# A change to a kernel

A Trainium2 kernel in raw Bass. Each change is traced through the code before it is run; then its result is given, and at the end why.

## The inputs

From the reference program:

~~~python
D_MODEL = 1024
BATCH = 1
SEQ = 256
DEPTH = 2
CHUNK = 64
MEM_LEN = 256
Q_BLOCK = 128
N_MIXERS = 2
DA_HEADS = 6
DA_HEAD_DIM = 64
DA_WIDTH = DA_HEADS * 2 * DA_HEAD_DIM
HG_HEADS = 6
HG_KEY_DIM = 128
HG_VAL_DIM = 128
HG_KEY_WIDTH = HG_HEADS * HG_KEY_DIM
HG_VAL_WIDTH = HG_HEADS * HG_VAL_DIM
MEM_HEADS = 4
MEM_HEAD_DIM = 64
MEM_WIDTH = MEM_HEADS * MEM_HEAD_DIM
MIX_WIDTH = DA_WIDTH + MEM_WIDTH
D_FF_DENSE = 2816
N_EXPERTS = 8
TOP_K = 2
D_FF_EXPERT = 3584
EPS = 1e-6
MASK_VALUE = -1e30
N_A = (DEPTH + 1) // 2
N_B = DEPTH // 2
F32 = jnp.float32
DEPTH_2 = 1
D_MIX = D_MODEL
GLA_HEADS = 4
GLA_DV = (D_MIX // 2) // GLA_HEADS
GLA_DK = GLA_DV // 2
GLA_GATE_RANK = 16
GLA_TAU = 16.0
GLA_CHUNK = 64
MOBA_HEADS = 8
MOBA_HD = (D_MIX - GLA_HEADS * GLA_DV) // MOBA_HEADS
MOBA_BLOCK = 256
MOBA_TOPK = 3
MOBA_QCHUNK = 8
REL_BUCKETS = 32
REL_MAX_DIST = 128
D_FF = 4 * D_MODEL
N_ADA = 6
GLA_QK_W = GLA_HEADS * GLA_DK
GLA_V_W = GLA_HEADS * GLA_DV
D_IN = sum(IN_WIDTHS)
def setup_inputs(seed=0):
    out = dict(first_inputs(seed))
    for name, value in second_inputs(seed + 1).items():
        if name != "x":
            out[name + "_2"] = value
    return out
def setup_inputs(seed=0):
    import zlib
    import numpy as np
    out = dict(_drawn_inputs(seed))
    spreads = {}
    factors = {'a_lam_k1': 3.059,
     'a_lam_q2': 3.217,
     'a_subln': 6.119,
     'a_mem_norm': 8.0,
     'b_norm_mix': 4.196,
     'b_out_norm': 8.0,
     'b_mem_norm': 8.0,
     'dense_norm': 4.298,
     'b_gla_gate_2': 3.188,
     'g_gla_out_2': 3.45,
     'moe_norm': 8.0}
    for name, (base, spread) in spreads.items():
        noise = np.random.default_rng([zlib.crc32(name.encode()), seed]).standard_normal(out[name].shape)
        drawn = base * np.exp(spread * noise) if base else spread * noise
        out[name] = __import__('jax').numpy.asarray(drawn.astype(out[name].dtype))
    for name, factor in factors.items():
        out[name] = (out[name] * factor).astype(out[name].dtype)
    return out
~~~

## The kernel

This version passes the check below. Parts that the changes do not touch are left out, as marked.

~~~python
from contextlib import ExitStack
import numpy as np
import concourse.bass as bass
from concourse import mybir
F32 = mybir.dt.float32
F32R = mybir.dt.float32r
BF16 = mybir.dt.bfloat16
I32 = mybir.dt.int32
U32 = mybir.dt.uint32
ALU = mybir.AluOpType
ACT = mybir.ActivationFunctionType
AX = mybir.AxisListType
P = 128
SEQ = 256
TILES = SEQ // P
D = 1024
# ... lines 17 to 88 left out
        at = (TILES - 1 - tile) * SEQ
# ... lines 90 to 120 left out
def program(nc, A, consts, buckets, out, semaphores, numbers, known, stages, capacity):
# ... lines 122 to 128 left out
    def at(*label):
        if known is None:
            return semaphore("prep_dry"), 1
        name, n = known[label]
        return semaphore(name), n
    with ctx:
# ... lines 135 to 143 left out
        hT_hi, hT_lo = hT[:, 0], hT[:, 1]
        con = sb("con", [P, C_CON])
        mix = sb("mix", [P, TILES, D])
# ... lines 147 to 224 left out
        bank = [ctx.enter_context(nc.psum_tensor(f"bank{i}", [P, 512], F32)) for i in range(8)]
# ... lines 226 to 228 left out
        rel_rows = nc.dram_tensor("rel_rows", (2 * MOBA_PAIRS, 2 * SEQ), F32, kind="Internal").ap()
# ... lines 230 to 321 left out
        class Item:
            def __init__(self, n, tag, kind, q, k, probs, mixed, turned, v, dv, first, own, turn_in=None, values=None):
# ... lines 324 to 327 left out
                self.values = self.scores[0] if values is None else bank[values[0]][:, values[1]:values[1] + SEQ]
# ... lines 329 to 389 left out
                        lambda m, t: kvl[:, t, 256 + (2 * i + m) * 64:256 + (2 * i + m + 1) * 64], 64, 768 + i * P, (2 * i, 2 * i + 1))
        b_items = [b_mem_item(i) for i in range(MEM_PAIRS)]
        M0 = 3 * 512 + GLA_RANK
        moba_qT, moba_kT = (ada[:, 1 + i, :].rearrange("p (i s) -> p i s", i=MOBA_PAIRS) for i in range(2))
        MOBA_SEEN = (P, SEQ)
# ... lines 395 to 401 stand in the diff
            return moba_late[:, i % 2, m, :]
# ... lines 403 to 408 stand in the diff
            return proj2[:, t, M0 + 1024 + (2 * i + m) * 64:M0 + 1024 + (2 * i + m + 1) * 64]
        LEVELS = 7
        class Decayed:
            def __init__(self, tag, groups, per, place, keys, v, apart=None):
# ... lines 413 to 445 left out
            def rows(self, h):
                n = P // self.per
                return slice((h % self.per) * n, (h % self.per + 1) * n)
# ... lines 449 to 495 left out
        gla = Decayed("gla", GLA_HEADS // 2, 2, work2, proj2[:, 0, 0:512],
                      lambda h, t: proj2[:, t, 512 + h * P:512 + (h + 1) * P],
                      ([mix[:, 0, 0:256], mix[:, 1, 0:256]], proj2[:, 1, 0:512]))
# ... lines 499 to 520 left out
        taken = [taken_a, kv[:, :, :, :].rearrange("p z t n -> p z (t n)")]
# ... lines 522 to 620 left out
        def _(sp):
# ... lines 622 to 636 left out
            def load_pieces(g, pieces):
# ... lines 638 to 641 left out
                for n, src in enumerate(pieces):
                    sp.dma_start(dst[:, :, 256 * n:256 * n + 256], src).then_inc(ring.landed[g % RING], 16)
# ... lines 644 to 753 left out
        def _(pool):
# ... lines 755 to 757 left out
            def load_gain():
                n = uses[0]
                name = GAINS[n]
                src = A[name]
                if len(src.shape) == 2:
                    src = src[0]
                if n >= 2:
                    pool.wait_ge(*at("gain used", n - 2))
                pool.dma_start(gain[:, n % 2, 0:src.shape[0]], src.partition_broadcast(P)).then_inc(gain_in[n % 2], 16)
# ... lines 767 to 788 left out
            if have("experts"):
# ... lines 790 to 792 left out
                for e, again in [(e, 1) for e in range(EXPERTS)] + [(LAST, 0)]:
                    pool.dma_start(y_place(e, again).rearrange("p (a d) -> p a d", a=4),
                                   y_zero[:, :].unsqueeze(1).broadcast_to([P, 4, 256])).then_inc(y_cleared, 16)
# ... lines 796 to 876 left out
            def load_bias(i):
                for m in range(2):
                    src = bass.AP(rel_rows.tensor, (2 * i + m) * 2 * SEQ, [[1, P], [P, TILES], [1, SEQ]])
                    pool.dma_start(bias_place(i)[:, m], src).then_inc(loaded[f"bias{i % 2}"], 16)
# ... lines 881 to 892 left out
                    pool.tensor_tensor(o, a, b, ALU.mult).then_inc(S("gla", "keys", level), 1)
            if have("moba"):
                for i in range(2, MOBA_PAIRS):
                    pool.wait_ge(*at("moba", "max", i - 2))
# ... lines 897 to 900 left out
        def flat(ap):
            return ap.rearrange("p a b -> p (a b)")
# ... lines 903 to 906 left out
        def _(act):
# ... lines 908 to 923 left out
            def squares(name, src, junk, ready):
                act.wait_ge(*ready)
                n = NORMS.index(name)
                act.activation(junk, src[:, 0, :], ACT.Square, accum_out=squares_of[:, n, 0:1]).then_inc(S(name, "squares"), 1)
# ... lines 928 to 937 left out
            def norm(tag, src, junk, ready):
                load_sqrt()
                act.wait_ge(*ready)
                act.activation(junk[:, 0, 0:D], src[:, 0, :], ACT.Square, accum_out=sumsq[:, 0:1]).then_inc(S(tag, "squares"), 1)
# ... lines 942 to 957 left out
            def leave(name, j, dst, normed=None):
                c, n = COLS[name][j]
                act.wait_ge(ring.used, G[name] + 2 * j + 2)
                if normed is not None and j == 0:
                    act.wait_ge(*at(normed, "scale"))
# ... lines 963 to 978 left out
            def early_turns(tag, turns, j):
                for c, (after, _, _, dst, scale) in enumerate(turns):
                    if after == j:
                        act.wait_ge(*at(tag, "turned", c))
                        src = bank[6 + c % 2][:, 0:512]
# ... lines 984 to 988 left out
                        elif c in (2, 7):
                            act.activation(flat(dst), src, ACT.Copy, scale=scale).then_inc(S(tag, "taken", c), 1)
# ... lines 991 to 993 left out
            def exponentials(it, p_free):
# ... lines 995 to 1007 left out
                e.then_inc(S(it.tag, "exp"), 1)
# ... lines 1009 to 1061 left out
            def prepare():
                act.wait_ge(*at("lam sums"))
                act.activation(neg_lam[:, 0:2], neg_lam[:, 0:2], ACT.Exp).then_inc(S("lam exp"), 1)
                act.wait_ge(*at("lb shifted"))
                act.activation(lb[:, 1, :], lb[:, 1, :], ACT.Exp).then_inc(S("lb exp"), 1)
# ... lines 1067 to 1166 left out
            if have("a_out"):
                S.stage("a_out")
                def mix_hi(n):
                    act.wait_ge(*at("mix_a", "turned", n))
                    act.activation(flat(hT_hi[:, 2 * n:2 * n + 2, :]), bank[6 + n % 2][:, :], ACT.Copy).then_inc(S("mix_a", "hi", n), 1)
# ... lines 1172 to 1285 left out
            if have("b_out"):
                S.stage("b_out")
                def mix_hi(n):
                    act.wait_ge(*at("mix_b", "turned", n))
                    act.activation(flat(hT_hi[:, 2 * n:2 * n + 2, :]), bank[6 + n % 2][:, :], ACT.Copy).then_inc(S("mix_b", "hi", n), 1)
# ... lines 1291 to 1294 left out
                for n in range(2, 4):
                    mix_hi(n)
                product("b_out", None)
            if have("route"):
# ... lines 1299 to 1314 left out
                act.activation(ratio[:, 1, :], ratio[:, 0, :], ACT.Exp).then_inc(S("route", "exp"), 1)
# ... lines 1316 to 1415 left out
            if have("ada"):
                S.stage("ada")
                load_sqrt()
                for i, (c, t) in enumerate(LAST_BLOCKS):
                    cols, junk = slice(c * 512, (c + 1) * 512), slice(i * 512, (i + 1) * 512)
# ... lines 1421 to 1428 left out
            if have("in_2"):
                S.stage("in_2")
                split_hi(ring, in2(0, 0), 0)
                for n in range(4):
                    act.wait_ge(*at("norm_2", "modulated", n))
                    act.activation(flat(hT_hi[:, 2 * n:2 * n + 2, :]), flat(modulated[:, 2 * n:2 * n + 2, :]), ACT.Copy)\
# ... lines 1435 to 1462 left out
                def moba_exp(i):
                    act.wait_ge(*at("moba", "max", i))
                    for m in range(2):
                        for t in range(TILES):
                            j, p = 2 * m + t, moba_probs(i, m, t)
                            e = act.activation(p, p, ACT.Exp, bias=top[:, i, j:j + 1], scale=-1.0, accum_out=sums[:, i, j:j + 1])
                    e.then_inc(S("moba", "exp", i), 1)
                def moba_turned_out(i):
                    act.wait_ge(*at("moba", "turned", i))
                    if i >= 2:
                        act.wait_ge(*at("moba", "values", i - 2))
                    for m in range(2):
                        c = act.activation(moba_turned(i, m), bank[MOBA_TURNS[i][m]][:, 0:SEEN], ACT.Copy)
# ... lines 1476 to 1483 stand in the diff
                split_hi(ring, in2(1, 1), 0)
                act.wait_ge(ring.used, in2(0, 1) + 1)
                act.activation(flat(gla.q), bank[0][:, :], ACT.Copy, scale=PAIR_SCALE)
                act.activation(flat(gla.k), bank[1][:, :], ACT.Copy).then_inc(block_out, 1)
# ... lines 1488 to 1510 left out
                split_hi(ring, G["out_2"], 0)
                moba_exp(3)
                moba_turned_out(2)
                for n in range(2):
# ... lines 1515 to 1526 stand in the diff
            if have("out_2"):
                S.stage("out_2")
                product("out_2", None)
            if have("ff_2"):
# ... lines 1531 to 1544 left out
                for n in range(4):
                    act.wait_ge(*at("norm_ff", "modulated", n))
                    act.activation(flat(hT_hi[:, 2 * n:2 * n + 2, :]), flat(modulated[:, 2 * n:2 * n + 2, :]), ACT.Copy)\
# ... lines 1548 to 1582 left out
        def _(dve):
            S = Signals("vector", semaphore, numbers)
            S.stage("prep")
            def f32(ap):
                return ap.bitcast(F32)
            def split_lo(R, g, rounds, n=UNIT):
# ... lines 1589 to 1593 left out
                dve.tensor_tensor(w_lo[:, g % SPLIT, 0:n], raw[:, g % RING, 0:n], f32(w_hi[:, g % SPLIT, 0:n]),
                                  ALU.subtract).then_inc(R.lo, 1)
# ... lines 1596 to 1598 left out
            def norm(tag, src, dst, n, ada_at=None):
                dve.wait_ge(*ready_for(at)[tag])
                dve.tensor_tensor_reduce(mix[:, 1, :], src[:, 1, :], src[:, 1, :], 1.0, 0.0, ALU.mult, ALU.add, sumsq[:, 1:2])\
# ... lines 1602 to 1614 left out
                for t in range(TILES):
                    h = dve.scalar_tensor_tensor(out=dst[:, t, 0:D], in0=src[:, t, :], scalar=rstd[:, t:t + 1], in1=g,
# ... lines 1617 to 1628 left out
            def squares(name, src, junk, ready):
                n = NORMS.index(name)
                dve.wait_ge(*ready)
                dve.tensor_tensor_reduce(junk, src[:, 1, :], src[:, 1, :], 1.0, 0.0, ALU.mult, ALU.add, squares_of[:, n, 1:2])\
# ... lines 1633 to 1643 left out
            def gain_lo(tag, n, gain_name, b):
                dve.wait_ge(*at(tag, "hi", n))
                for i in range(2):
                    k = 2 * n + i
                    o = dve.scalar_tensor_tensor(out=hT_lo[:, k, :], in0=bank[b][:, i * SEQ:(i + 1) * SEQ], scalar=gain_at(gain_name, k),
                                                 in1=f32(hT_hi[:, k, :]), op0=ALU.mult, op1=ALU.subtract)
                o.then_inc(S(tag, "taken", n), 1)
            def turn_split(tag):
                for n in range(4):
                    dve.wait_ge(*at(tag, "hi", n))
                    dve.tensor_tensor(flat(hT_lo[:, 2 * n:2 * n + 2, :]), bank[6 + n % 2][:, :],
                                      f32(flat(hT_hi[:, 2 * n:2 * n + 2, :])), ALU.subtract).then_inc(S(tag, "taken", n), 1)
# ... lines 1656 to 1673 left out
            def mixed(it, free):
                s0, s1 = sums[:, it.n, 0:2], sums[:, it.n, 2:4]
                dve.wait_ge(*at(it.tag, "exp"))
# ... lines 1677 to 1687 left out
            def value_out(it, behind=None):
                o = it.values[:, 0:SEQ]
                if it.kind == "diff":
                    dve.wait_ge(*at((behind or it).tag, "values"))
# ... lines 1692 to 1698 left out
                else:
                    r = sums[:, it.n, :]
                    dve.wait_ge(*at(it.tag, "exp"))
                    dve.reciprocal(r, r).then_inc(S(), 1)
                    dve.wait_ge(*S.last())
                    dve.wait_ge(*at(it.tag, "values"))
                    dve.tensor_tensor(mix[:, :, it.first:it.first + P].rearrange("p t (m d) -> p m t d", m=2),
                                      o.rearrange("p (m t d) -> p m t d", m=2, t=TILES),
                                      r.rearrange("p (m t) -> p m t", m=2).unsqueeze(3).broadcast_to([P, 2, TILES, 64]),
# ... lines 1708 to 1731 left out
            def head_scale(tag, n, column):
                g = gain_row(n, P)
                for h in range(HG_HEADS):
# ... lines 1735 to 1737 left out
                    if h % 2:
                        o.then_inc(S(tag, "normed", h // 2), 1)
# ... lines 1740 to 1766 left out
            def keep_diagonal():
# ... lines 1768 to 1770 left out
                dve.copy_predicated(hgrn.att.rearrange("p t h d -> p (t h) d"), ident.bitcast(U32).unsqueeze(1).broadcast_to([P, count, P]),
                                    hgrn.diagonal().unsqueeze(2).broadcast_to([P, count, P])).then_inc(S("hgrn", "own"), 1)
# ... lines 1773 to 1810 left out
            def dense_hidden_lo(step, p):
                for t in range(TILES):
                    dve.wait_ge(dense_loop.hid_hi, TILES * (step + p) + t + 1)
                    dve.tensor_tensor(hid_lo[:, p, :, t * P:(t + 1) * P],
                                      bank[2 * (p % 2) + t][:, 0:HID].rearrange("p (k s) -> p k s", k=2),
                                      f32(hid_hi[:, p, :, t * P:(t + 1) * P]), ALU.subtract).then_inc(dense_loop.hid_lo, 1)
# ... lines 1817 to 1889 left out
            if have("a_in"):
# ... lines 1891 to 1896 left out
                dve.tensor_tensor(lb[:, 1, :], lb_logits, lb_logits, ALU.subtract).then_inc(S("lb shifted"), 1)
                dve.wait_ge(*at("lam exp"))
                dve.tensor_tensor(neg_lam[:, 2:3], neg_lam[:, 1:2], neg_lam[:, 0:1], ALU.subtract).then_inc(S(), 1)
                dve.wait_ge(*S.last())
                dve.tensor_scalar(neg_lam[:, 2:3], neg_lam[:, 2:3], -LAM_INIT, None, ALU.add).then_inc(S(), 1)
                dve.wait_ge(*at("lb exp"))
# ... lines 1903 to 1906 left out
                dve.tensor_tensor(lb[:, 2, :], lb[:, 1, :], lb[:, 1, :], ALU.subtract).then_inc(S(), 1)
# ... lines 1908 to 1948 left out
            if have("diff"):
# ... lines 1950 to 1961 left out
                def head_scales(h0, h1):
# ... lines 1963 to 1965 left out
                    for h in range(h0, h1, 2):
# ... lines 1967 to 1970 left out
                        dve.tensor_tensor(o, o, r.unsqueeze(3).broadcast_to([P, TILES, 2, P]), ALU.mult)\
                           .then_inc(S("diff", "normed", h // 2), 1)
# ... lines 1973 to 1978 left out
                def mix_lo(n):
                    dve.wait_ge(*at("mix_a", "hi", n))
                    dve.tensor_tensor(flat(hT_lo[:, 2 * n:2 * n + 2, :]), bank[6 + n % 2][:, :],
                                      f32(flat(hT_hi[:, 2 * n:2 * n + 2, :])), ALU.subtract).then_inc(S("mix_a", "taken", n), 1)
# ... lines 1983 to 2079 left out
            if have("hgrn"):
# ... lines 2081 to 2111 left out
                for h in range(0, HG_HEADS, 2):
# ... lines 2113 to 2117 left out
                    dve.tensor_tensor(o, o, r.unsqueeze(3).broadcast_to([P, TILES, 2, P]), ALU.mult).then_inc(S("hgrn", "normed", h // 2), 1)
                S.also("mix_b")
                def mix_lo(n):
                    dve.wait_ge(*at("mix_b", "hi", n))
                    dve.tensor_tensor(flat(hT_lo[:, 2 * n:2 * n + 2, :]), bank[6 + n % 2][:, :],
                                      f32(flat(hT_hi[:, 2 * n:2 * n + 2, :])), ALU.subtract).then_inc(S("mix_b", "taken", n), 1)
# ... lines 2124 to 2132 left out
            if have("route"):
# ... lines 2134 to 2159 left out
                dve.tensor_tensor(ratio[:, 0, :], best[:, :, 1], best[:, :, 0], ALU.subtract).then_inc(S("route", "gap"), 1)
# ... lines 2161 to 2183 left out
            def route_rest():
# ... lines 2185 to 2212 left out
                dve.wait_ge(*at("route", "exp"))
# ... lines 2214 to 2218 left out
            if have("experts"):
# ... lines 2220 to 2369 left out
                for i, (c, t) in enumerate(LAST_BLOCKS):
                    cols = slice(c * 512, (c + 1) * 512)
# ... lines 2372 to 2380 left out
            if have("ada"):
# ... lines 2382 to 2394 left out
                for c in range(2):
                    cols = slice(c * 512, (c + 1) * 512)
# ... lines 2397 to 2406 left out
            def modulated_lo(tag, n):
                dve.wait_ge(*at(tag, "hi", n))
                dve.tensor_tensor(flat(hT_lo[:, 2 * n:2 * n + 2, :]), flat(modulated[:, 2 * n:2 * n + 2, :]),
                                  f32(flat(hT_hi[:, 2 * n:2 * n + 2, :])), ALU.subtract).then_inc(S(tag, "taken", n), 1)
            if have("in_2"):
# ... lines 2412 to 2432 left out
                def gate_sums():
                    dve.wait_ge(*at("gla", "soft"))
                    dve.scalar_tensor_tensor(out=gla_second, in0=gla_second, scalar=0.0, in1=gla_first, op0=ALU.min, op1=ALU.subtract)                       .then_inc(S(), 1)
# ... lines 2436 to 2442 left out
                    dve.tensor_tensor(by_chunk(gla_second), b, middle.broadcast_to(every), ALU.subtract)
                    dve.tensor_tensor(by_chunk(flat(gla.before)), end.broadcast_to(every), b, ALU.subtract).then_inc(S("gla", "sums"), 1)
# ... lines 2445 to 2448 left out
                    dve.tensor_tensor(gla_second, flat(gla.k), gla_down, ALU.mult).then_inc(S("gla", "operands"), 1)
# ... lines 2450 to 2455 left out
                def keep_chunks():
# ... lines 2457 to 2459 left out
                    mask = chunk_mask[:, :].bitcast(U32).unsqueeze(1).broadcast_to([P, 4, P])
# ... lines 2461 to 2463 left out
                def keep_halves():
# ... lines 2465 to 2467 left out
                    odd = mask[:, 0:CHUNK].unsqueeze(1).broadcast_to([P, 4, CHUNK])
# ... lines 2469 to 2472 left out
                def moba_max(i):
                    dve.wait_ge(loaded[f"bias{i % 2}"], 32 * (i // 2 + 1))
                    if i >= 2:
                        dve.wait_ge(*at("moba", "turned", i - 2))
                    dve.wait_ge(*at("moba", "scores", i))
                    for m in range(2):
                        for t in range(TILES):
                            j, n = 2 * m + t, MOBA_SEEN[t]
                            bias = bias_place(i)[:, m, t, ::-1][:, 0:n]
# ... lines 2482 to 2498 stand in the diff
                    dve.wait_ge(*S.last())
                    g = gain_row(4, GLA_W)
                    for n in range(2):
# ... lines 2502 to 2507 stand in the diff
                    dve.wait_ge(*S.last())
                    dve.tensor_scalar(sq, sq, 1.0 / P, EPS, ALU.mult, ALU.add).then_inc(S("gla", "head variance"), 1)
                def head_scales():
                    dve.wait_ge(*at("gla", "head deviation"))
                    dve.reciprocal(headsq[:, :], headsq[:, :]).then_inc(S(), 1)
                    dve.wait_ge(*S.last())
                    for t in range(TILES):
                        o = mix[:, t, 0:512].rearrange("p (h d) -> p h d", d=P)
                        r = headsq[:, t * GLA_HEADS:(t + 1) * GLA_HEADS].unsqueeze(2).broadcast_to([P, GLA_HEADS, P])
                        dve.tensor_tensor(o, o, r, ALU.mult).then_inc(S("gla", "scaled", t), 1)
                def gated_heads(t):
                    dve.wait_ge(*at("gla", "scaled", t))
                    dve.wait_ge(*at("gla", "silu", t))
# ... lines 2521 to 2528 stand in the diff
                    dve.wait_ge(ada_back[n], 16)
                split_lo(ring, in2(1, 0), 0)
                gate_row()
                split_lo(ring, in2(1, 1), 0)
# ... lines 2533 to 2537 left out
                keep_chunks()
                split_lo(ring, in2(3, 1), 0)
                keep_halves()
                split_lo(ring, in2(4, 0), 0)
# ... lines 2542 to 2561 stand in the diff
                    mix_lo(n)
            if have("out_2"):
                S.stage("out_2")
                def add_gated(j, t, ready):
                    c = slice(j * 512, (j + 1) * 512)
# ... lines 2567 to 2570 left out
                def half_squares(j):
                    dve.wait_ge(*at("out_2", "added", j, 1))
                    c = slice(j * 512, (j + 1) * 512)
# ... lines 2574 to 2584 left out
            if have("ff_2"):
# ... lines 2586 to 2616 left out
                def hidden_lo(step):
                    p = step % 2
                    for b in range(FF_BLOCKS):
                        dve.wait_ge(ff_loop.hid_hi, FF_BLOCKS * step + b + 1)
                        dve.tensor_tensor(hid2_lo[:, p, b, :], hid2[:, p, b, :], f32(hid2_hi[:, p, b, :]), ALU.subtract)\
# ... lines 2622 to 2636 left out
                for i, (t, c) in enumerate(FF_BANKS):
                    dve.wait_ge(*(at("ff_2", "bank", i) if i < 3 else (ring.used, G["ff_2"] + 4 * FF2_STEPS)))
                    cols = slice(c * 512, (c + 1) * 512)
# ... lines 2640 to 2644 left out
            if have("final"):
                S.stage("final")
                g = gain_row(5)
                def result(t, c):
                    cols = slice(c * 512, (c + 1) * 512)
# ... lines 2650 to 2664 left out
        def _(pe):
            S = Signals("tensor", semaphore, numbers)
            S.stage("prep")
            def consume(R, g, rounds, products, between=None, inner=None, halfway=None):
# ... lines 2669 to 2671 left out
                for i, (out_, terms, start, stop) in enumerate(products):
                    if i == 1 and inner is not None:
                        inner()
                    for n, (hi, lo, c, w) in enumerate(terms):
                        pe.matmul(out_, hi, w_hi[:, s, c:c + w], start=(start and n == 0), stop=False, skip_group_check=True)
                        mm = pe.matmul(out_, lo, w_hi[:, s, c:c + w], start=False, stop=False, skip_group_check=True)
# ... lines 2678 to 2681 left out
                for i, (out_, terms, start, stop) in enumerate(products):
                    for n, (hi, lo, c, w) in enumerate(terms):
                        mm = pe.matmul(out_, hi, w_lo[:, s, c:c + w], start=False, stop=(stop and n == len(terms) - 1),
                                       skip_group_check=True)
# ... lines 2686 to 2688 left out
            def consume_pairs(g, tag, pairs, outs, n, start=False, between=None):
                s = g % SPLIT
                pe.wait_ge(ring.hi, g + 1)
                for pair in pairs:
                    for label, rows_ in (("hi", hT_hi), ("taken", hT_lo)):
                        pe.wait_ge(*at(tag, label, pair))
                        for t, out_ in enumerate(outs):
                            for k in (2 * pair, 2 * pair + 1):
                                c = (k - 2 * min(pairs)) * n
                                opening = start and label == "hi" and k == 2 * pairs[0]
                                mm = pe.matmul(out_, rows_[:, k, t * P:(t + 1) * P], w_hi[:, s, c:c + n], start=opening, stop=False,
                                               skip_group_check=True)
# ... lines 2701 to 2704 left out
                for t, out_ in enumerate(outs):
                    for pair in pairs:
                        for k in (2 * pair, 2 * pair + 1):
                            c = (k - 2 * min(pairs)) * n
                            mm = pe.matmul(out_, hT_hi[:, k, t * P:(t + 1) * P], w_lo[:, s, c:c + n], start=False,
                                           stop=(not start and pair == pairs[-1] and k % 2 == 1), skip_group_check=True)
                mm.then_inc(ring.used, 1)
            def consume_rising(g, tag, h, outs, n, start, between=None, inner=None):
                s = g % SPLIT
                pe.wait_ge(ring.hi, g + 1)
                for pair in (2 * h, 2 * h + 1):
                    pe.wait_ge(*at(tag, "hi", pair))
                    for t, out_ in enumerate(outs):
                        for k in (2 * pair, 2 * pair + 1):
                            c = (k - 4 * h) * n
                            pe.matmul(out_, hT_hi[:, k, t * P:(t + 1) * P], w_hi[:, s, c:c + n], start=(start and k == 4 * h), stop=False,
                                      skip_group_check=True)
                if inner is not None:
                    inner()
                for pair in (2 * h, 2 * h + 1):
                    pe.wait_ge(*at(tag, "taken", pair))
                    for t, out_ in enumerate(outs):
                        for k in (2 * pair, 2 * pair + 1):
                            c = (k - 4 * h) * n
                            mm = pe.matmul(out_, hT_lo[:, k, t * P:(t + 1) * P], w_hi[:, s, c:c + n], start=False, stop=False,
                                           skip_group_check=True)
# ... lines 2731 to 2734 left out
                for t, out_ in enumerate(outs):
                    for k in range(4 * h, 4 * h + 4):
                        c = (k - 4 * h) * n
                        mm = pe.matmul(out_, hT_hi[:, k, t * P:(t + 1) * P], w_lo[:, s, c:c + n], start=False,
                                       stop=(not start and k == 4 * h + 3), skip_group_check=True)
# ... lines 2740 to 2760 left out
            def consume_by_bank(R, g, tag, products, between=None):
# ... lines 2762 to 2764 left out
                for i, (out_, terms, start, stop) in enumerate(products):
# ... lines 2766 to 2775 left out
                    for n, (hi, lo, c, w) in enumerate(terms):
                        mm = pe.matmul(out_, hi, w_lo[:, s, c:c + w], start=False, stop=(stop and n == len(terms) - 1),
                                       skip_group_check=True)
# ... lines 2779 to 2829 left out
            def turn_probs(it, free):
                if free is not None:
                    pe.wait_ge(*free)
                pe.wait_ge(*at(it.tag, "exp" if it.kind == "mem" else "mixed"))
# ... lines 2834 to 2836 left out
            def value_products(it, free):
# ... lines 2838 to 2843 left out
                mm.then_inc(S(it.tag, "values"), 1)
# ... lines 2845 to 2895 left out
            def seed(banks):
                for b in banks:
                    pe.matmul(bank[b][:, :], zero[:, :], con[:, 0:SEQ].bitcast(BF16), start=True, stop=False,
                              skip_group_check=True)
# ... lines 2900 to 3048 left out
            if have("a_out"):
                S.stage("a_out")
                def turn_mix(n):
                    pe.wait_ge(*(at("diff", "normed", n) if n < 3 else at("a_mem1", "out")))
                    if n >= 2:
                        pe.wait_ge(*at("mix_a", "taken", n - 2))
                    turn_pair("mix_a", mix, n, 6 + n % 2)
# ... lines 3056 to 3080 left out
            if have("b_in"):
                S.stage("b_in")
                def sum_ada(first, last):
                    for j in range(first, last):
                        quad, turn_ = j % QUADS, j // QUADS
                        mm = pe.matmul(bank[2][32 * quad:32 * quad + 32, :], one_row[:, ADA_TURNS - 1 - turn_:ADA_TURNS + 31 - turn_],
                                       work[:, j * 512:(j + 1) * 512], start=(turn_ == 0), stop=(turn_ == ADA_TURNS - 1),
                                       skip_group_check=True)
# ... lines 3089 to 3144 left out
            if have("b_out"):
                S.stage("b_out")
                def turn_mix(n):
                    pe.wait_ge(*(at("hgrn", "normed", n) if n < 3 else at("mix_b")))
                    if n >= 2:
                        pe.wait_ge(*at("mix_b", "taken", n - 2))
                    turn_backward("mix_b", mix, n, 6 + n % 2)
# ... lines 3152 to 3159 left out
            if have("route"):
                S.stage("route")
                def route_products(k0):
                    for n in range(k0 // 2, k0 // 2 + 2):
                        pe.wait_ge(*at("norm_moe", "copied", n))
                    for k in range(k0, k0 + 4):
                        mm = pe.matmul(bank[0][0:EXPERTS, 0:SEQ], w_router[:, k, :], moe_xT(k), start=(k == 0), stop=(k == KC - 1),
                                       skip_group_check=True)
# ... lines 3168 to 3312 left out
            if have("in_2"):
# ... lines 3314 to 3319 left out
                def rank_rows():
                    pe.wait_ge(loaded["wrank"], 16)
                    pe.wait_ge(*at("norm_2", "modulated", 3))
                    for k in range(KC):
                        quad = k % RANK_GROUPS
                        mm = pe.matmul(bank[4][RANK_COLS * quad:RANK_COLS * (quad + 1), 0:SEQ], w_rank[:, k, :], modulated[:, k, :],
                                       start=(k < RANK_GROUPS), stop=(k >= KC - RANK_GROUPS), skip_group_check=True)
# ... lines 3327 to 3334 left out
                def chunk_level():
                    pe.wait_ge(*at("gla", "operands"))
                    q, k = gla_heads(gla_first), gla_heads(gla_second)
                    for n, (h, t) in enumerate(gla.outs):
                        r, cols = gla.rows(h), slice(t * P, (t + 1) * P)
# ... lines 3340 to 3373 left out
                def moba_scores(i, *free):
                    for f in free:
                        pe.wait_ge(*f)
                    for t in range(TILES):
                        for m in range(2):
                            r = slice(64 * m, 64 * m + 64)
                            mm = pe.matmul(bank[MOBA_SCORES[i][m]][:, t * SEQ:t * SEQ + MOBA_SEEN[t]], moba_qT[r, i, t * P:(t + 1) * P],
# ... lines 3381 to 3387 stand in the diff
                        for j, (s, t) in enumerate(((0, 0), (0, 1), (1, 1))):
                            mm = pe.transpose(bank[MOBA_TURNS[i][m]][:, j * P:(j + 1) * P], moba_probs(i, m, t)[:, s * P:(s + 1) * P], ident)
                    mm.then_inc(S("moba", "turned", i), 1)
                def moba_values(i):
# ... lines 3392 to 3411 stand in the diff
                        gate_rows()
                    if u == 8:
                        moba_scores(0, in2_left(2), at("gla", "kept", LEVELS))
                    if u == 9:
                        moba_scores(2, in2_left(3))
                        moba_turn(0)
                    if u == 10:
                        moba_scores(3, at("moba", "probsT", 1))
                        moba_values(0)
# ... lines 3421 to 3431 stand in the diff
                    if u == 5:
                        chunk_level()
                    if u == 6:
                        half_level()
                    if u == 7:
                        cross_level()
                    if u == 8:
                        moba_scores(1, at("gla", "cross"))
                    if u == 9:
# ... lines 3441 to 3448 stand in the diff
                    if j == 5:
                        pe.wait_ge(*at("moba", "max", 2))
                    for h in range(2):
                        u = 2 * j + h + 1
                        products = [(bank[2 * (j % 2) + t][:, 0:n], columns_terms(in2_half(j, h), t, n), h == 0, h == 1) for t in range(TILES)]
# ... lines 3454 to 3462 left out
            if have("out_2"):
                S.stage("out_2")
                def turn_gla():
                    for n in range(2):
                        turn_mix(n)
                for j in range(2):
                    for part_ in range(2):
                        h = 1 - part_
                        if j == 0:
                            pe.wait_ge(*at("mix_2", "taken", 2 if part_ == 0 else 1))
                        products = [(out2_bank(j, t)[:, :], columns_terms(h, t, 512), part_ == 0, part_ == 1) for t in range(TILES)]
                        if (j, part_) == (0, 0):
                            consume_pairs(G["out_2"], "mix_2", (2, 3), [out2_bank(0, t)[:, :] for t in range(TILES)], 512, True, turn_gla)
# ... lines 3476 to 3479 left out
            if have("ff_2"):
# ... lines 3481 to 3490 left out
                def up_low(step, h):
                    g = ff_up(step, h)
                    pe.wait_ge(ring.lo, g + 1)
                    for b in range(FF_BLOCKS):
                        for k in range(4):
                            mm = pe.matmul(up_bank(step, b)[:, 0:SEQ], block_of(w_lo, g, k, b), hT_hi[:, 4 * h + k, :], start=False,
                                           stop=(h == 1 and k == 3), skip_group_check=True)
# ... lines 3498 to 3500 left out
                def up(step, h):
# ... lines 3502 to 3505 left out
                    for k in range(4):
                        for b in range(FF_BLOCKS):
                            mm = pe.matmul(up_bank(step, b)[:, :].rearrange("p (a s) -> p a s", a=2), block_of(w_hi, g, k, b),
                                           hT[:, :, 4 * h + k, :], start=(h == 0 and k == 0), stop=False, skip_group_check=True)
# ... lines 3510 to 3522 left out
                def first_up(h):
                    g = ff_up(0, h)
                    pe.wait_ge(ring.hi, g + 1)
                    for part_, label, rows_ in ((0, "hi", hT_hi), (1, "taken", hT_lo)):
                        for k in range(4):
                            if k % 2 == 0:
                                pe.wait_ge(*at("norm_ff", label, 2 * h + k // 2))
                            for b in range(FF_BLOCKS):
                                mm = pe.matmul(up_bank(0, b)[:, part_ * SEQ:(part_ + 1) * SEQ], block_of(w_hi, g, k, b),
                                               rows_[:, 4 * h + k, :], start=(part_ == 0 and h == 0 and k == 0), stop=False,
                                               skip_group_check=True)
# ... lines 3534 to 3550 left out
def build(nc, shapes, known=None, stages=STAGES, capacity=CAPACITY):
    A = {n: nc.dram_tensor(f"in_{n}", s, F32, kind="ExternalInput").ap() for n, s in shapes.items()}
# ... lines 3553 to 3569 left out
~~~

## The check

Each version is built for the chip and then run in the instruction-level simulator with its race detector on. The run must end, and the outputs must be finite and agree with the reference within bounds. A version can fail by a data race, a semaphore race, a deadlock, NaN or inf, wrong values, a read of memory that it has not written, or a refusal by the build. The simulator fills memory that was never written with NaN and refuses most reads of bytes that still belong to an earlier tile.

## Change 1, to the kernel above

~~~diff
--- before.py
+++ after.py
@@ -395,7 +395,7 @@
         MOBA_SCORES = [(4, 5), (6, 7), (2, 3), (6, 7)]
         MOBA_TURNS = [(4, 5), (6, 7), (4, 5), (6, 7)]
         MOBA_VALUES = [(4, 0), (4, SEQ), (4, 0), (6, 0)]
-        MIX2_BANKS = [0, 1, 5, 7]
+        MIX2_BANKS = [0, 1]
         def moba_probs(i, m, t):
             return proj2[:, i % 2, M0 + 512 * m + t * SEQ:M0 + 512 * m + t * SEQ + MOBA_SEEN[t]]
         def moba_turned(i, m):
@@ -403,6 +403,14 @@
         def moba_value_bank(i):
             b, c = MOBA_VALUES[i]
             return bank[b][:, c:c + SEQ]
+        def moba_early():
+            return mix[:, 0, 512:D]
+        def mixed_columns(n):
+            if n < 2:
+                return [(slice(2 * n, 2 * n + 2), bank[MIX2_BANKS[n]][:, :])]
+            if n == 2:
+                return [(slice(4, 6), moba_early())]
+            return [(slice(6 + i, 7 + i), moba_value_bank(2 + i)) for i in range(2)]
         def out2_bank(j, t):
             return bank[4 + 2 * j + t]
         def moba_v(i, m, t):
@@ -1476,8 +1484,10 @@
                     c.then_inc(S("moba", "probsT", i), 1)
                 def mix_hi(n):
                     act.wait_ge(ring.used, in2(5, 0) + (1 if n >= 2 else 2))
-                    act.wait_ge(*at("mix_2", "turned", n))
-                    act.activation(flat(hT_hi[:, 2 * n:2 * n + 2, :]), bank[MIX2_BANKS[n]][:, :], ACT.Copy).then_inc(S("mix_2", "hi", n), 1)
+                    act.wait_ge(*(at("mix_2", "turned", n) if n < 2 else at("moba", "out") if n == 2 else at("moba", "values", 3)))
+                    for k, src in mixed_columns(n):
+                        o = act.activation(flat(hT_hi[:, k, :]), src, ACT.Copy)
+                    o.then_inc(S("mix_2", "hi", n), 1)
                 split_hi(ring, in2(1, 0), 0)
                 act.wait_ge(*at("gla", "rank"))
                 act.activation(gla_rankT(), bank[4][:, 0:SEQ], ACT.Copy).then_inc(S("gla", "rankT"), 1)
@@ -1515,12 +1525,12 @@
                     act.wait_ge(*at("gla", "weighted", n))
                     act.activation(gla_squares[:, 512 * n:512 * n + 512], bank[n][:, :], ACT.Square).then_inc(S("gla", "squared", n), 1)
                 moba_turned_out(3)
+                mix_hi(2)
                 head_norm("gla")
-                mix_hi(2)
+                mix_hi(3)
                 for t in range(TILES):
                     act.wait_ge(*(at("in_2", "bank", 0) if t == 0 else (ring.used, in2(5, 1) + 1)))
                     act.activation(proj2[:, t, 1024:1536], bank[2 + t][:, :], ACT.Silu).then_inc(S("gla", "silu", t), 1)
-                mix_hi(3)
                 split_hi(ring, G["out_2"] + 1, 0)
                 for n in range(2):
                     mix_hi(n)
@@ -2482,17 +2492,19 @@
                             o = dve.tensor_tensor_reduce(moba_probs(i, m, t), bank[MOBA_SCORES[i][m]][:, t * SEQ:t * SEQ + n], bias,
                                                          -1.0, HUGE, ALU.add, ALU.min, top[:, i, j:j + 1])
                     o.then_inc(S("moba", "max", i), 1)
-                def moba_out(i):
+                def moba_scale(i):
                     r = sums[:, i, :]
                     dve.wait_ge(*at("moba", "exp", i))
                     dve.reciprocal(r, r).then_inc(S(), 1)
                     dve.wait_ge(*S.last())
-                    dve.wait_ge(*at("moba", "values", max(i, 1)))
-                    c = 512 + i * P
-                    dve.tensor_tensor(mix[:, :, c:c + P].rearrange("p t (m d) -> p m t d", m=2),
-                                      moba_value_bank(i).rearrange("p (m t d) -> p m t d", m=2, t=TILES),
-                                      r.rearrange("p (m t) -> p m t", m=2).unsqueeze(3).broadcast_to([P, 2, TILES, 64]),
-                                      ALU.mult).then_inc(S("moba", "out", i), 1)
+                    for m in range(2):
+                        for t in range(TILES):
+                            p = moba_probs(i, m, t)
+                            o = dve.tensor_scalar(p, p, r[:, 2 * m + t:2 * m + t + 1], None, ALU.mult)
+                    o.then_inc(S("moba", "scaled", i), 1)
+                def moba_out():
+                    dve.wait_ge(*at("moba", "values", 1))
+                    dve.tensor_copy(moba_early(), bank[4][:, :]).then_inc(S("moba", "out"), 1)
                 sq = headsq[:, 0:TILES * GLA_HEADS]
                 def head_weights():
                     dve.memset(headsq[:, :], 1.0).then_inc(S(), 1)
@@ -2502,6 +2514,7 @@
                         dve.wait_ge(*at("gla", "piece", n))
                         dve.tensor_tensor(mix[:, n, 0:512], bank[n][:, :], g, ALU.mult).then_inc(S("gla", "weighted", n), 1)
                     S.also("gain used", 4)
+                    moba_scale(3)
                     for n in range(2):
                         dve.wait_ge(*at("gla", "squared", n))
                     dve.tensor_reduce(sq, gla_squares.rearrange("p (h d) -> p h d", d=P), AX.X, ALU.add).then_inc(S(), 1)
@@ -2521,8 +2534,9 @@
                     dve.tensor_tensor(mix[:, t, 0:512], mix[:, t, 0:512], proj2[:, t, 1024:1536], ALU.mult).then_inc(S("gla", "normed", t), 1)
                 def mix_lo(n):
                     dve.wait_ge(*at("mix_2", "hi", n))
-                    dve.tensor_tensor(flat(hT_lo[:, 2 * n:2 * n + 2, :]), bank[MIX2_BANKS[n]][:, :],
-                                      f32(flat(hT_hi[:, 2 * n:2 * n + 2, :])), ALU.subtract).then_inc(S("mix_2", "taken", n), 1)
+                    for k, src in mixed_columns(n):
+                        o = dve.tensor_tensor(flat(hT_lo[:, k, :]), src, f32(flat(hT_hi[:, k, :])), ALU.subtract)
+                    o.then_inc(S("mix_2", "taken", n), 1)
                 split_lo(ring, in2(0, 1), 0)
                 modulation_row()
                 for n in (1, 2):
@@ -2542,20 +2556,20 @@
                 moba_max(0)
                 split_lo(ring, in2(4, 1), 0)
                 moba_max(1)
+                moba_scale(0)
+                moba_scale(1)
                 moba_max(2)
                 split_lo(ring, in2(5, 0), 0)
-                moba_out(0)
+                moba_out()
+                moba_scale(2)
                 split_lo(ring, in2(5, 1), 0)
-                moba_out(1)
                 moba_max(3)
                 head_weights()
                 split_lo(ring, G["out_2"], 0)
                 head_scales()
                 mix_lo(2)
-                moba_out(2)
-                moba_out(3)
+                mix_lo(3)
                 gated_heads(0)
-                mix_lo(3)
                 gated_heads(1)
                 split_lo(ring, G["out_2"] + 1, 0)
                 for n in range(2):
@@ -3381,7 +3395,7 @@
                                            moba_kT[r, i, 0:MOBA_SEEN[t]], start=True, stop=True)
                     mm.then_inc(S("moba", "scores", i), 1)
                 def moba_turn(i, *free):
-                    pe.wait_ge(*at("moba", "exp", i))
+                    pe.wait_ge(*at("moba", "scaled", i))
                     for f in free:
                         pe.wait_ge(*f)
                     for m in range(2):
@@ -3392,20 +3406,14 @@
                     pe.wait_ge(*in2_left(3))
                     pe.wait_ge(*at("moba", "probsT", i))
                     for m in range(2):
-                        for t in range(TILES):
-                            o = moba_value_bank(i)[:, (2 * m + t) * 64:(2 * m + t + 1) * 64]
-                            for s in range(t + 1):
-                                mm = pe.matmul(o, moba_turned(i, m)[:, (t + s) * P:(t + s + 1) * P], moba_v(i, m, s),
-                                               start=(s == 0), stop=(s == t))
+                        o = moba_value_bank(i)[64 * m:64 * m + 64, :]
+                        pe.matmul(o, moba_v(i, m, 0), moba_turned(i, m)[:, 0:SEQ], start=True, stop=False, skip_group_check=True)
+                        mm = pe.matmul(o[:, P:SEQ], moba_v(i, m, 1), moba_turned(i, m)[:, SEQ:SEQ + P], start=False, stop=True,
+                                       skip_group_check=True)
                     mm.then_inc(S("moba", "values", i), 1)
                 def turn_mix(n):
-                    if n < 2:
-                        for t in range(TILES):
-                            pe.wait_ge(*at("gla", "normed", t))
-                    else:
-                        for i in (2 * n - 4, 2 * n - 3):
-                            pe.wait_ge(*at("moba", "out", i))
-                        pe.wait_ge(*at("moba", "probsT", n))
+                    for t in range(TILES):
+                        pe.wait_ge(*at("gla", "normed", t))
                     turn_pair("mix_2", mix, n, MIX2_BANKS[n])
                 def amid(u):
                     if u == 2:
@@ -3421,11 +3429,10 @@
                         moba_values(1)
                     if u == 11:
                         gla_values()
-                        moba_turn(2, at("moba", "out", 0), at("moba", "out", 1))
+                        moba_turn(2, at("moba", "out"))
                     if u == 12:
                         moba_values(2)
                         moba_values(3)
-                        turn_mix(2)
                 def behind(u):
                     if u == 1:
                         rank_rows()
@@ -3441,8 +3448,6 @@
                         moba_turn(1)
                     if u == 11:
                         moba_turn(3)
-                    if u == 12:
-                        turn_mix(3)
                 for j, (c, n) in enumerate(COLS["in_2"]):
                     if j >= 2:
                         pe.wait_ge(*in2_left(j - 2))
~~~

### Trace

1. Hunks in order.
 - `MIX2_BANKS` shrinks to banks 0 and 1.
 - New `moba_early()` is mix[:,0,512:1024]. New `mixed_columns(n)` gives the sources of hT columns: bank 0/1 for n<2, `moba_early` for n=2, value banks 2 and 3 for n=3.
 - ACT `mix_hi` waits "moba out" for n=2 and "moba values 3" for n=3. ACT order becomes turned_out(3), mix_hi(2), head_norm, mix_hi(3).
 - DVE `moba_out(i)` is split into `moba_scale(i)` (probs times 1/sum, in place) and a single `moba_out()` copying bank 4.
 - `head_weights` gains `moba_scale(3)`; `mix_lo` walks `mixed_columns`; the DVE order changes.
 - PE `moba_turn` waits "scaled"; `moba_values` writes a transposed [64m.., 256] result; `turn_mix` serves only n<2; turn(2) waits the one "out"; turn_mix(2) and turn_mix(3) go.

2. Values layout. The turned blocks are (s,t) = (0,0),(0,1),(1,1). The first matmul takes moba_v(i,m,0), 64 columns, against turned[:,0:256], giving all 256 tokens from keys 0-127. The second adds keys 128-255 to columns 128:256. The result is feature 64m+d by token, and pair i maps to hT column 4+i, matching the old offset 512 + i*P. Shapes: [64,256] at output partitions 0 and 64; operands are the same two tensors with roles swapped.

3. Does a start=True clear another open group? m=0 covers quadrants 0-1, m=1 covers 2-3. The Trainium skill's PSUM page states that `first_mm` clears bits for the whole bank but only on the quadrants written, and leaves data. For i=1 in bank 4, columns 256:512, pair 0's group is already finished; its data stays. The accumulating second matmul finds its bits set by the first one. Sound.

4. `moba_scale`. The divisor r[:, 2m+t] matches the accum column j = 2m+t. Each scale follows `wait_ge(*at("moba","exp",i))` and a wait on the reciprocal. Turn(i) then waits "scaled", whose increment is on the fourth op of the in-order Vector queue. max(2) rewrites the probs of pair 0 only after "turned 0". Closed.

5. Could the added waits form a cycle? PE at u=9 needs scaled 0; DVE reaches it after split_lo(4,1) and max(1), and max(1) needs scores 1, issued behind u=8. ACT's order of split_hi(4,1) against turned_out(0) lies in left-out lines 1488-1510, so that edge cannot be decided here. Turn(2) at u=11 needs out (values 1, issued at u=10) and scaled 2 (exp 2). Turn(3) behind u=11 needs scaled 3: DVE passes split_lo(5,1), max(3) and the gla pieces, while ACT does split_hi(out_2) and exp(3). turned_out(3) needs turned 3, and scaled 3 precedes the "gla squared" wait. No cycle appears in the printed lines.

6. Bank 4 up to u=12. values 0 and 1 fill all 512 columns; `moba_out` copies them after values 1; turn(2) overwrites bank 4 after `at("moba","out")`; turned_out(2) reads it; values(2) writes columns 0:256 after probsT 2. Bank 6 receives values(3) after probsT 3. These are ordered.

7. hT overwrites. mix_hi(2) and mix_hi(3) wait `ring.used, in2(5, 0) + 1`, as they did before, and mix_lo follows hi. mix_hi(3) waits values 3, which on in-order PE covers values 2 too.

8. When is bank 4 free again after values(2)? Its last readers are now mix_hi(3), `act.activation(flat(hT_hi[:, k, :]), src, ACT.Copy)` with src = bank[4][:,0:256], and mix_lo(3), the `tensor_tensor` with the same src. The last read is therefore announced by ("mix_2","taken",3).

9. The next writer: `out2_bank(j, t)` is `bank[4 + 2 * j + t]`, so j=0 writes banks 4 and 5. At j=0, part 0 the PE does `pe.wait_ge(*at("mix_2", "taken", 2 if part_ == 0 else 1))`, i.e. taken 2. It then calls consume_pairs with pairs (2, 3) and start True.

10. Does consume_pairs wait for pair 3 before it writes? It waits ring.hi, then for pair 2 waits hi 2 and issues `pe.matmul(out_, ...)` with `opening` True for k=4, out_ = bank[4][:, :]. It then waits taken 2 and issues four more. Only afterwards does it reach hi 3 and taken 3. So the opening matmul over bank 4, columns 0:512, needs only taken 2 and ring.hi for out_2, which ACT produced before exp(3).

11. Does taken 2 imply the pair-3 reads? DVE order is `mix_lo(2)`, `mix_lo(3)`, so taken 2 increments before the pair-3 subtraction starts. On ACT, mix_hi(3) follows head_norm; DVE's head_scales needs only head_norm's result, then mix_lo(2) runs beside mix_hi(3). Nothing makes taken 2 wait for hi 3. The order could be closed only by another PE wait in left-out lines, such as 3454-3462 of the in_2 loop, and no printed line supplies one.

12. Before the change the wait was enough: pair 2 sat in bank 5, pair 3 in bank 7, which j=0 does not touch, and value bank 2 was drained by `moba_out(2)` ahead of turn_mix(3). The removed waits on "moba out" 2 and 3 in turn_mix had ordered that drain before out_2 on PE. Now bank 4 is both pair 3's source and the first out_2 accumulator.

13. Concretely: DVE signals taken 2, PE opens bank 4 with start=True, while DVE's mix_lo(3), and possibly ACT's mix_hi(3), still read bank 4 columns 0:256. The PSUM page says a TensorE write against a Scalar or Vector access in one bank and quadrant is a collision, and the hardware does not arbitrate. Bank 6 for pair 3's other half is safe: j=1 comes after pair 3's taken wait in j=0.

14. Remaining operands. The mix_lo(2) source is SBUF, starting at partition 0 like hT_hi; the copy from PSUM to SBUF on Vector is legal; `tensor_scalar` with a [P,1] scalar is legal. mix[:,0,512:1024] is written by `moba_out` before mix_hi(2) waits on it.

15. Weighing: the bank-4 overwrite is unordered against two reads on every schedule. Wrong values could follow from it, but the race detector should report the conflict first. A cycle in the unseen ACT order remains only a possibility. The forecast is a data race on PSUM bank 4 between the first out_2 matmul and the reads of pair 3.

Verdict before the run: it fails with a data race (chance of passing: 6 in 100).

### Result

The version failed with a data race.

~~~text
PsumBankConflict: PSUM bank conflict (core 0): PE WRITE(bank4) and the earlier Activation READ(bank4) both use PSUM bank 4, partitions 0-31, and nothing orders them: the earlier instruction is Activation instruction #867 and engine PE is only synchronized with Activation instructions through #866.
Prior Instruction I-7347 : ACT Activation wait:S[tensor_in_2]>=24 out=[dt.float32r@hT_set+1536:[[4096, 128], [1, 256]]] in=[dt.float32@bank4_set:[[512, 128], [1, 256]], 0, 1, 0] func=ActivationFunctionType.Copy 
Current Instruction I-22286 :  PE Matmult wait:S[scalar_in_2]>=22 out=[dt.float32@bank4_set:[[512, 128], [1, 512]]] in=[dt.float32r@w_hi_set+2048:[[4096, 128], [1, 512]], dt.float32r@hT_set+1024:[[4096, 128], [1, 128]]] start_tensor_calc=True stop_tensor_calc=False tile_size=(128, 128) tile_position=(0, 0) 
~~~

## Trying a fix

Step 10 of the trace found this. Matmul I-22286 is the opening one: `hT_set+1024` is k=4, and it waits `scalar_in_2` >= 22. Read I-7347, Activation #867, writes `hT_set+1536`, k=6, pair 3; PE is synchronized only through #866.

~~~diff
--- before.py
+++ after.py
@@ -3475,5 +3475,5 @@
                         h = 1 - part_
                         if j == 0:
-                            pe.wait_ge(*at("mix_2", "taken", 2 if part_ == 0 else 1))
+                            pe.wait_ge(*at("mix_2", "taken", 3 if part_ == 0 else 1))
                         products = [(out2_bank(j, t)[:, :], columns_terms(h, t, 512), part_ == 0, part_ == 1) for t in range(TILES)]
                         if (j, part_) == (0, 0):
~~~

`mix_lo(3)` waits for hi 3 and signals taken 3 after its own reads, so waiting for taken 3 orders both engines' reads of banks 4 and 6 before out_2 opens. Hi 3 needs values 3 and `head_norm`, and taken 3 precedes `gated_heads` on Vector, so neither depends on out_2 and no cycle appears. The remaining risk is a second fault hidden by the first, in value rounding or unprinted lines. Chance of passing: 87 in 100.

The patched version passed the check.

The run confirms that waiting for taken 3 closes the conflict and that no second fault or deadlock was hidden; the patched version was not run on a chip. The patch cures the fault and keeps the whole change. Pair 2's opening products may no longer run beside `mix_hi(3)` and `mix_lo(3)`. Beside their reads of bank 4 the product into bank 4 never could. The same wait also covers bank 6, which j=1 opens later.

## Why change 1 failed

A matmul that writes a bank has to be ordered after the earlier reads of that bank in the same quadrants, on every engine. Which bank and which wait come from the code and the message; the Trainium skill's PSUM page says that TensorE against ScalarE or VectorE in one bank and quadrant is not arbitrated. Before the change, pair 3 was read from bank 7, and the waits in `turn_mix(3)` covered the read of bank 4 by `moba_out(2)`, so taken 2 was enough for the rest. A chip would likely be harmed, since `mix_lo(3)` reads bank 4 only after taken 2 (not run).

The trace in hindsight. The cause was reached; steps 8 to 11 decided it, and they hold. Step 13 named DVE's `mix_lo(3)` first and ACT only as possible; the message names ACT, and the DVE read is unordered by the same lines. Step 5 left the ACT order in left-out lines open. The patched version keeps the waits that step 5 follows, asks for taken 3 before out_2 opens, and ends, so that doubt closes. Step 11 noted that left-out lines could hold another wait; the message shows that none ordered this pair.

To carry over. When a change makes a PSUM bank the direct source of a later stage in place of a drained copy, find the next matmul that writes the bank and check that its waits cover the last reader on each engine, not just an earlier pair's.
